# A change to a kernel

A Trainium2 kernel in raw Bass. Each change is traced through the code before it is run; then its result is given, and at the end why.

## The inputs

From the reference program:

~~~python
D_MODEL = 1024
BATCH = 1
SEQ = 128
DEPTH = 4
DEC_BATCH = 1
DEC_SEQ = 256
PAST_LEN = 128
GRID_W = 64
N_MIXERS = 3
N_GMLP_LAYERS = (DEPTH + 2) // 3
N_SSD_LAYERS = (DEPTH + 1) // 3
N_HGRN_LAYERS = DEPTH // 3
ALPHA = (2.0 * DEPTH) ** 0.25
BETA = (8.0 * DEPTH) ** -0.25
LN_EPS = 1e-5
GMLP_CHUNK = 128
GMLP_WIDTH = 2 * D_MODEL
GMLP_GROUPS = 8
GMLP_GROUP_DIM = GMLP_WIDTH // GMLP_GROUPS
SSD_INNER = 2 * D_MODEL
SSD_HEADDIM = 64
SSD_HEADS = SSD_INNER // SSD_HEADDIM
SSD_GROUPS = 4
SSD_STATE = 128
SSD_CONV = 3
SSD_CHUNK = 128
SSD_CONV_DIM = SSD_INNER + 2 * SSD_GROUPS * SSD_STATE
SSD_IN_DIM = SSD_INNER + SSD_CONV_DIM + 2 * SSD_HEADS
HGRN_HEADS = 8
HGRN_KDIM = 128
HGRN_VDIM = D_MODEL // HGRN_HEADS
HGRN_KW = HGRN_HEADS * HGRN_KDIM
HGRN_VW = HGRN_HEADS * HGRN_VDIM
HGRN_CHUNK = 64
HGRN_IN_DIM = 3 * HGRN_KW + 2 * HGRN_VW
N_EXPERTS = 16
N_EXPERT_GROUPS = 4
EXPERTS_PER_GROUP = N_EXPERTS // N_EXPERT_GROUPS
TOP_K = 2
D_EXPERT = 256
~~~

The reference program's inputs, by name, type and shape:

~~~text
x_prompt: float32 [1, 128, 1024]
x_sample: float32 [1, 256, 1024]
state_ssd: float32 [1, 1, 2, 32, 64, 128]
state_hgrn: float32 [1, 1, 2, 8, 128, 128]
c: float32 [1, 1024]
c_ctx: float32 [1024]
w_mod: float32 [4, 1024, 6144]
b_mod: float32 [4, 6144]
ln_g: float32 [4, 2, 1024]
ln_b: float32 [4, 2, 1024]
gmlp_w_in: float32 [2, 1024, 4096]
gmlp_ln_g: float32 [2, 2048]
gmlp_ln_b: float32 [2, 2048]
gmlp_w_s: float32 [2, 8, 128, 128]
gmlp_b_s: float32 [2, 8, 128]
gmlp_w_out: float32 [2, 2048, 1024]
ssd_w_in: float32 [1, 1024, 5184]
ssd_conv_w: float32 [1, 3, 3072]
ssd_conv_b: float32 [1, 3072]
ssd_dt_bias: float32 [1, 2, 32]
ssd_a_log: float32 [1, 2, 32]
ssd_d_skip: float32 [1, 32]
ssd_norm_g: float32 [1, 2048]
ssd_w_out: float32 [1, 2048, 1024]
hgrn_w_in: float32 [1, 1024, 5120]
hgrn_lb_logits: float32 [4, 2, 1024]
hgrn_norm_g: float32 [1, 128]
hgrn_w_out: float32 [1, 1024, 1024]
moe_w_router: float32 [1024, 16]
moe_b_router: float32 [16]
moe_w_gu: float32 [4, 16, 1024, 512]
moe_w_down: float32 [4, 16, 256, 1024]
~~~

## The kernel

This version passes the check below. Parts that the changes do not touch are left out, as marked.

~~~python
import math
from contextlib import ExitStack
import concourse.bass as bass
import numpy as np
from concourse import mybir
F32 = mybir.dt.float32
F32R = mybir.dt.float32r
U32 = mybir.dt.uint32
I32 = mybir.dt.int32
BF16 = mybir.dt.bfloat16
ALU = mybir.AluOpType
ACT = mybir.ActivationFunctionType
AX = mybir.AxisListType
P = 128
D = 1024
KD = D // P
LC, LS = 128, 256
T = LC + LS
NT = T // P
DEPTH = 4
# ... lines 21 to 26 left out
SH, SP_, SG_, SN = 32, 64, 4, 128
SI = SH * SP_
SSD_IN = 2 * SI + 2 * SG_ * SN + 2 * SH
HH = 8
LEVELS = 7
# ... lines 32 to 62 left out
        for _ in range(n):
# ... lines 64 to 88 left out
        for what, _ in moe_order(l):
# ... lines 90 to 92 left out
    slots, fills, before, held, count, narrow, i = [], [], [], {}, [0] * RING, 0, 0
# ... lines 94 to 117 left out
def trunk(nc, A, O):
# ... lines 119 to 122 left out
    nth = [0]
# ... lines 124 to 129 left out
    with ctx:
# ... lines 131 to 155 left out
        ident = fixed("ident", [P, P])
# ... lines 157 to 163 left out
        def ar(name, shape, dt=F32, kb=0.0):
            return at(name, shape, dt, AR + int(kb * KB))
        def yr(name, shape, dt=F32, kb=0.0):
            assert kb * KB + 4 * int(np.prod(shape[1:])) <= 12 * KB, name
            return at(name, shape, dt, yoff + int(kb * KB))
# ... lines 169 to 233 left out
        ctm = ar("ctm", [P, 2, T + 4], F32, 82)
        szt = ar("szt", [P, 2, T], F32, 78)
        sgy = ar("sgy", [P, 2, T], F32, 81)
        ssq = ar("ssq", [P, 2, T], F32, 84)
        srr = ar("srr", [P, T], F32, 87)
        sout = ar("sout", [P, 2, T], F32, 0)
        s0 = yr("s0", [P, 2, 512], F32, 0)
        s1 = yr("s1", [P, 2, 512], F32, 4)
# ... lines 242 to 251 stand in the diff
        att = yr("att", [P, T], F32, 10)
        hs0 = yr("hs0", [P, 2, HH, P], F32, 0)
        hqe = yr("hqe", [P, 2, LS], F32, 8)
        hkh = ar("hkh", [P, 2, P], F32, 82)
        hkt = ar("hkt", [P, 2, P], F32, 83)
        hs1 = ar("hs1", [P, 2, P], F32, 84)
        hsto = [ar("hsto0", [P, P], F32, 75.5), yr("hsto1", [P, P], F32, 11.5)]
        hmask = ar("hmask", [P, T], F32, 86)
        lbt2 = ar("lbt", [P, 96], F32, 75.5)
        hed = ar("hed", [P, 2], F32, 85)
        hon = ar("hon", [P, 2, T], F32, 80)
        hrt = ar("hrt", [P, NT, HH], F32, 83)
        hrr = ar("hrr", [P, NT, HH], F32, 83.25)
        ps = ctx.enter_context(nc.psum_tensor("ps", [P, 8, 512], F32))
        def bank(b):
            return ps[:, b, 0:T]
        raw_in = [sem(f"raw_in{i}") for i in range(RING)]
        hst_out = [sem(f"hst_out{d}") for d in range(2)]
        names = """cols_in x_in consts_set hi_ready lo_ready sub_done w_sub wq_ready mac_step mod_summed mod_read cond_ready
# ... lines 271 to 277 left out
            xdd_ready st_done s1_ready stout_read seg_done seg_ready exp_ready ce_exp ce_ready w_ready ydone y_read
            z_act gz_ready gy_ready gsq_ready syh_ready syl_ready rms_done rms_std
            hgrn_in q_evac f_act k_ready f_ln scan_ready vi_evac u_sub u_exp uw_ready lv_done lv_read
            kh_exp kh_ready khT_done khT_read hst_done hs1_ready qe_exp qe_ready o_done o_read
            hms_done hstd rr_ready bc_done g_evac hg_act gated hon_ready hoh_ready hol_ready hmask_set conv_pad st_out edec_ready lb_act lb_vec""".split()
        S = {n: sem(n) for n in names}
# ... lines 284 to 287 left out
        def _(sp):
            def load(c, src):
                p = held_before[c]
                if p is None:
                    if slot_of[c] >= RAW:
                        sp.wait_ge(S["sub_done"], nth[2 * c])
                elif chunk_rows[p] > 0:
                    sp.wait_ge(S["sub_done"], nth[2 * p] + 2)
                elif chunk_rows[p] == 0:
# ... lines 297 to 299 left out
                fill(c, src)
            def fill(c, src):
                dst = ring[:, slot_of[c], :].rearrange("p (k n) -> p k n", k=src.shape[1])
                sp.dma_start(dst, src).then_inc(raw_in[slot_of[c]], 16)
# ... lines 304 to 318 left out
            for j in range(START_MODS):
                load_mod(0, j)
                if j == 3:
                    sp.dma_start(x[:, :, :], A["x_t"]).then_inc(S["x_in"], 16)
                    sp.dma_start(h32[:, :, 0:LS], A["pos_t"]).then_inc(S["x_in"], 16)
                    sp.dma_start(ident[:, :], A["masks"][:, 0:P]).then_inc(S["x_in"], 16)
                    sp.dma_start(le0[:, :], A["masks"][:, P:2 * P]).then_inc(S["const_in"], 16)
                    sp.dma_start(wrt[:, :, :], A["w_router"].rearrange("(k p) e -> p k e", p=P)).then_inc(S["router_in"], 16)
            for l in range(DEPTH):
# ... lines 328 to 363 left out
                else:
# ... lines 365 to 367 left out
                    sp.dma_start(lvl[:, :, :], A["levels"]).then_inc(S["hgrn_in"], 16)
                    sp.dma_start(hs0[:, :, :, :], A["s_hgrn"]).then_inc(S["hgrn_in"], 16)
# ... lines 370 to 392 left out
            sp.dma_start(O["y_t"], x[:, :, :]).then_inc(S["out_done"], 16)
            sp.wait_ge(S["out_done"], 16)
            sp.wait_ge(S["st_out"], 16 * 2 * SG_)
            for d in range(2):
                sp.wait_ge(hst_out[d], 16 * HH)
        def sb(name, j=0):
            part = places[name]
            return 2 * part[j // 2] + j % 2 if j < 2 * len(part) else 2 * part[-1] + 2 + j - 2 * len(part)
        def end_of_experts(l):
            return 2 * places[l, "D"][-1] + 2
        STATES = ((0, 0), (0, 1), (1, 0), (2, 1))
# ... lines 404 to 408 left out
        def toks(t):
            return slice(t * P, (t + 1) * P)
        def act_ssd(act, l, feed):
            for j in range(24):
                s = sb((l, "xs"), j)
                if j == 0:
                    feed(sb((l, "dt")) + 3)
                    act.wait_ge(S["dt_vec"], 1)
                    act.activation(dtw[:, 2, :], dtw[:, 1, :], ACT.Exp).then_inc(S["dt_act"], 1)
                    act.activation(ea[:, :], c_("alog", 0, 64), ACT.Exp).then_inc(S["dt_act"], 1)
# ... lines 419 to 421 left out
                    act.activation(dend[:, :, :], dend[:, :, :], ACT.Exp).then_inc(S["dt_act"], 1)
                    act.activation(edec[:, :, :], ps[:, 5, 0:NT * 64].rearrange("p (t h) -> p t h", t=NT),
                                   ACT.Exp).then_inc(S["dt_act"], 1)
                    act.wait_ge(S["conv_pad"], 1)
                feed(s + 3)
                act.wait_ge(S["sub_done"], nth[s] + 1)
# ... lines 428 to 430 left out
                act.activation(stg[:, j % 2, LC + 3:T + 3], ps[:, j % 4, LC:T], ACT.Copy).then_inc(S["stage_ready"], 1)
                for i in ([j - 1] if j else []) + ([23] if j == 23 else []):
# ... lines 433 to 435 left out
                    act.activation(dst[:, LC:T], ctm[:, i % 2, LC + 2:T + 2], ACT.Silu).then_inc(S["xbc_ready"], 1)
            feed(sb((l, "z")) + 3)
            for n in range(15):
# ... lines 439 to 441 left out
                act.activation(dst, ps[:, 4 + n % 4, :], ACT.Copy).then_inc(S["xpose_read"], 1)
            for g in range(SG_):
                act.wait_ge(S["cb_done"], g + 1)
                act.activation(cb[:, :, :].rearrange("p t n -> p (t n)"), bank(6 + g % 2), ACT.Copy).then_inc(S["cb_read"], 1)
                for d in range(2):
                    act.wait_ge(S["st_done"], 4 * g + d + 1)
                    act.activation(sce[0][:, d, :, :].rearrange("p a b -> p (a b)"), ps[:, 4 + d, :], ACT.Copy).then_inc(S["stout_read"], 1)
                    act.wait_ge(S["stout_read"], 2 * g + d + 1)
                    act.dma_start(O["n_ssd"][d][:, g * 512:(g + 1) * 512],
                                  sce[0][:, d, :, :].rearrange("p a b -> p (a b)")).then_inc(S["st_out"], 16)
                for u in range(6 * g, 6 * g + 6):
                    t = (u % 6) // 2
                    act.wait_ge(S["seg_ready"], u + 1)
                    act.activation(se[u % 2][:, :, :, :], se[u % 2][:, :, :, :], ACT.Exp).then_inc(S["exp_ready"], 1)
                    if t:
# ... lines 457 to 462 left out
                        act.activation(sce[u % 2][:, :, :, :].rearrange("p d r n -> p d (r n)"),
                                       ps[:, 2 * (u % 2):2 * (u % 2) + 2, :], ACT.Exp).then_inc(S["ce_exp"], 1)
                    if z_of(u) is not None:
                        feed(sb((l, "z"), z_of(u)) + 3)
                    if z_pair(u) is not None:
                        act.wait_ge(S["sub_done"], nth[sb((l, "z"), z_pair(u) + 1)] + 1)
                        act.activation(ps[:, 4:6, 0:T], ps[:, 4:6, 0:T], ACT.Silu).then_inc(S["z_act"], 2)
            for j in range(17):
                if j % 2 == 0 and j < 8:
                    feed(sb((l, "z"), SCAN_Z + j // 2) + 3)
                if j % 2 == 0 and 2 <= j < 10:
                    f = SCAN_Z + j // 2 - 1
                    act.wait_ge(S["sub_done"], nth[sb((l, "z"), f)] + 1)
                    if f >= SCAN_Z + 2:
                        act.wait_ge(S["gz_ready"], f - 1)
                    act.activation(szt[:, f % 2, :], bank(f % 4), ACT.Silu).then_inc(S["z_act"], 1)
                if j:
# ... lines 480 to 484 left out
                    act.activation(syh[:, j - 1, :], sgy[:, (j - 1) % 2, :], ACT.Copy).then_inc(S["syh_ready"], 1)
# ... lines 486 to 507 left out
        def pe_ssd(pe, l, claim, release, full, by_token, out_tiles):
# ... lines 509 to 543 left out
            for n in range(15):
# ... lines 545 to 547 left out
                for i in range(4):
                    src = xs[:, 4 * g + i, toks(t)] if g < 4 else bc[:, i, toks(t)]
# ... lines 550 to 562 left out
            for g in range(SG_):
# ... lines 564 to 580 left out
                for u in range(6 * g, 6 * g + 6):
# ... lines 582 to 591 left out
                    for r in range(4):
                        o = ps[64 * (r % 2):64 * (r % 2) + 64, 6 + u % 2, (r // 2) * P:(r // 2 + 1) * P]
                        hc = slice((4 * q + r) * SP_, (4 * q + r + 1) * SP_)
# ... lines 595 to 599 left out
                    if z_of(u) is not None:
                        f = z_of(u)
                        s = sb((l, "z"), f)
                        pe.wait_ge(S["lo_ready"], nth[s] + 1)
# ... lines 604 to 612 left out
            for j in range(16):
                if j % 2 == 0 and j < 8:
                    f = SCAN_Z + j // 2
                    s = sb((l, "z"), f)
                    pe.wait_ge(S["lo_ready"], nth[s] + 1)
# ... lines 618 to 624 left out
        def dve_ssd(dve, l, link, start_residual, residual, out_chunk_mods, mod_take):
            w3 = lambda n: dtw[:, n, :].rearrange("p (t h) -> p t h", t=NT)
            dve.wait_ge(S["sub_done"], nth[sb((l, "dt"))] + 2)
# ... lines 628 to 646 left out
            dve.tensor_tensor(dend[:, :, :].rearrange("p t h -> p (t h)"), ps[:, 5, 0:NT * 64],
                              acs[:, :, :].rearrange("p t h -> p (t h)"), ALU.subtract).then_inc(S["dt_vec"], 1)
# ... lines 649 to 681 left out
            for g in range(SG_):
# ... lines 683 to 697 left out
                for u in range(6 * g, 6 * g + 6):
# ... lines 699 to 713 left out
                    dve.tensor_tensor(swt[:, :, :], e[:, 0, :, :], cb[:, t, :].unsqueeze(1).to_broadcast([P, 4, P]),
# ... lines 715 to 737 left out
            for m in range(KD):
                out_chunk_mods(l, m, 1)
                dve.wait_ge(S["sub_done"], nth[sb((l, "out"), 2 * m + 1)] + 1)
                link(dve.tensor_tensor(sout[:, m % 2, :], bank(m % 4), srr[:, :], ALU.mult))
# ... lines 742 to 744 left out
        def act_hgrn(act, l, feed):
            feed(sb((l, "q")) + 3)
            act.wait_ge(S["lb_vec"], 1)
            act.activation(lbt2[:, 0:64], lbt2[:, 0:64], ACT.Exp).then_inc(S["lb_act"], 1)
            for j in range(8):
                s = sb((l, "q"), j)
                feed(s + 3)
                act.wait_ge(S["sub_done"], nth[s] + 1)
                act.activation(hq[:, j, :], bank(j % 4), ACT.Copy).then_inc(S["q_evac"], 1)
            for j in range(16):
                s = sb((l, "f"), j)
                feed(s + 3)
                act.wait_ge(S["sub_done"], nth[s] + 1)
                act.activation(hk[:, j // 8, j % 8, :], bank(j % 4), ACT.Sigmoid).then_inc(S["f_act"], 1)
            for c in range(4):
                s = sb((l, "i"), 2 * c)
                feed(s + 3)
                act.wait_ge(S["sub_done"], nth[s] + 2)
                for t in range(NT):
                    ins = act.activation(hv[:, t, c * 256:(c + 1) * 256], ps[:, 3 * (c % 2) + t, 0:256], ACT.Copy)
                ins.then_inc(S["vi_evac"], 1)
                if c < 2:
                    act.wait_ge(S["k_ready"], 8 * (c + 1))
                    act.activation(hf[:, c, :, :], hf[:, c, :, :], ACT.Ln).then_inc(S["f_ln"], 1)
            feed(sb((l, "g")) + 3)
            def head_over(h):
# ... lines 771 to 810 stand in the diff
            act.wait_ge(S["hms_done"], 1)
            act.activation(hrt[:, :, :], ps[:, 2, SUM_COL:SUM_COL + NT * HH].rearrange("p (t h) -> p t h", h=HH), ACT.Sqrt, bias=eps[:, 0:1],
                           scale=1.0 / P).then_inc(S["hstd"], 1)
            act.wait_ge(S["sub_done"], nth[sb((l, "g"), HH - 1)] + 1)
            act.activation(hf[:, 0, HH - 1, :], bank(GATE_BANK), ACT.Silu).then_inc(S["hg_act"], 1)
            for d in range(2):
                act.wait_ge(hst_out[d], 16 * HH)
            for j in range(HH):
                act.wait_ge(S["hon_ready"], j + 1)
                act.activation(hoh[:, j, :], hon[:, j % 2, :], ACT.Copy).then_inc(S["hoh_ready"], 1)
            feed(sb((l, "out")) + 3)
            for m in range(8):
                feed(sb((l, "out"), m + 1) + 3)
        GATE_BANK, SUM_COL = 3, 400
# ... lines 825 to 836 stand in the diff
            pool.memset(hmask[:, :].rearrange("p (t n) -> p t n", t=NT)[:, :, 0:1], 0.0).then_inc(S["hmask_set"], 1)
# ... lines 838 to 860 stand in the diff
                pool.tensor_tensor(hol[:, j, :], hon[:, j % 2, :], hoh[:, j, :].bitcast(F32), ALU.subtract).then_inc(S["hol_ready"], 1)
        def pe_hgrn(pe, l, claim, release, full, by_token, out_tiles, mod_sum, product):
            for part, n, name in (("q", 8, "q_evac"), ("f", 16, "f_act")):
                for j in range(n):
                    s = sb((l, part), j)
                    pe.wait_ge(S["lo_ready"], nth[s] + 1)
                    claim(j % 4, name, j + 1)
                    full(s, bank(j % 4), hh, hl, arrives=("hl_ready", 8 * l) if part == "q" and j == 0 else None)
                    if part == "f" and j == 2 * MOD_GROUP:
                        mod_sum(6 * l + 5)
            for c in range(4):
                s = sb((l, "i"), 2 * c)
                pe.wait_ge(S["lo_ready"], nth[s] + 2)
# ... lines 874 to 883 left out
            def gate_step(h, k):
                s = sb((l, "g"), h)
                if k == 0:
                    pe.wait_ge(S["lo_ready"], nth[s] + 1)
                    if h:
                        pe.wait_ge(S["g_evac"], h)
                w = slice(k * P, (k + 1) * P)
                ins = product(bank(GATE_BANK), whi[:, nth[s] % SPL, w], wlo[:, nth[s] % SPL, w], hh[:, k, :], hl[:, k, :], k == 0, k == KD - 1)
                if k == KD - 1:
                    ins.then_inc(S["sub_done"], 1)
            def square_sums(h):
                pe.wait_ge(S["o_read"], h + 1)
                for t in range(NT):
                    c = SUM_COL + t * HH + h
# ... lines 898 to 941 stand in the diff
                    if t:
# ... lines 943 to 948 stand in the diff
                release[b] = (S[v[0]], v[1])
            pe.wait_ge(S["rr_ready"], 1)
            for h in range(HH):
                claim(h % 4, "hon_ready", h + 1)
                for t in range(NT):
                    ins = pe.matmul(ps[:, h % 4, toks(t)], hrr[:, t, h:h + 1].to_broadcast([P, P]), ident[:, :], start=True, stop=True)
                ins.then_inc(S["bc_done"], 1)
            out_tiles(l, hoh, hol, 1, "hol_ready", 0)
        def dve_hgrn(dve, l, link, start_residual, residual, out_chunk_mods, mod_take, mod_chunk):
# ... lines 958 to 962 left out
            link(dve.tensor_tensor(lbt2[:, 0:64].rearrange("p (i c) -> p i c", i=DEPTH), c_("lbl", 0, 64).rearrange("p (i c) -> p i c", i=DEPTH),
                                   e(4).unsqueeze(1).to_broadcast([P, DEPTH, 16]), ALU.subtract))
# ... lines 965 to 972 left out
            link(dve.tensor_tensor(e(4), e(4), e(0), ALU.subtract))
            link(dve.tensor_scalar(e(5), e(4), -1.0, 1.0, ALU.mult, ALU.add))
            for j in range(16):
# ... lines 976 to 980 left out
                f, k = hf[:, j // 8, j % 8, :], hk[:, j // 8, j % 8, :]
                link(dve.tensor_scalar(f, k, e(5)[:, j:j + 1], e(4)[:, j:j + 1], ALU.mult, ALU.add))
                dve.tensor_scalar(k, f, -1.0, 1.0, ALU.mult, ALU.add).then_inc(S["k_ready"], 1)
            dve.wait_ge(S["hmask_set"], 2)
            for j in range(16):
                dve.wait_ge(S["f_ln"], j // 8 + 1)
                f = hf[:, j // 8, j % 8, :]
                f = f[:, ::-1] if j >= 8 else f
                dve.tensor_tensor_scan(f, hmask[:, :], f, 0.0, ALU.mult, ALU.add).then_inc(S["scan_ready"], 1)
# ... lines 990 to 1049 stand in the diff
                    dve.reciprocal(hrr[:, :, :], hrt[:, :, :]).then_inc(S["rr_ready"], 1)
                dve.wait_ge(S["hg_act"], j + 1)
                dve.wait_ge(S["o_read"], j + 1)
                dve.tensor_tensor(hq[:, j, :], hq[:, j, :], hf[:, 0, j, :], ALU.mult).then_inc(S["gated"], 1)
            for j in range(HH):
                dve.wait_ge(S["gated"], j + 1)
                dve.wait_ge(S["bc_done"], j + 1)
                if j >= 2:
                    dve.wait_ge(S["hol_ready"], j - 1)
                dve.scalar_tensor_tensor(out=hon[:, j % 2, :], in0=hq[:, j, :], scalar=c_("hng", 0), in1=bank(j % 4), op0=ALU.mult,
# ... lines 1060 to 1062 left out
            for m in range(KD):
                out_chunk_mods(l, m, 2)
                dve.wait_ge(S["sub_done"], nth[sb((l, "out"), m)] + 1)
                residual(l, m, bank(m % 4), 16)
                for group in sums_after(l, m):
                    mod_take(group)
        def split_waits(eng, n):
            c = order_of[n] // 2
            chunk_in(eng, c)
            if n >= SPL:
                eng.wait_ge(S["sub_done"], n - SPL + 1)
            for l in range(DEPTH - 1):
                if n == nth[end_of_experts(l)]:
# ... lines 1076 to 1083 left out
        def split_sub(w, s0):
            return w[:, nth[s0] % SPL, :].rearrange("p (k n) -> p k n", k=min(chunk_rows[s0 // 2], KD))
# ... lines 1086 to 1093 left out
        def _(act):
            chain = Chain(act, S["act_step"])
            fed = [0]
            def high(n):
                s0 = order_of[n]
                split_waits(act, n)
                act.activation(split_sub(whi, s0), raw_sub(s0), ACT.Copy).then_inc(S["hi_ready"], 1)
            def feed(upto):
                first = min(upto - SPL + 1, NSUB)
                while fed[0] <= min(nth[first] + SPL - 1, nth[NSUB] - 1) and order_of[fed[0]] // 2 < first // 2 + RAW:
                    high(fed[0])
                    fed[0] += 1
            def layer_norm(q, last=False):
# ... lines 1107 to 1110 left out
                act.activation(std[:, :], bank(5), ACT.Sqrt, bias=eps[:, 0:1]).then_inc(S["std_ready"], 1)
                l, w = q // 2, q % 2
                for k in range(KD):
                    act.wait_ge(S["norm_ready"], 8 * q + k + 1)
                    act.activation(x[:, k, :], y[:, k, :], ACT.Identity, scale=c_("lng", (2 * l + w) * 8 + k),
                                   bias=c_("lnb", (2 * l + w) * 8 + k)).then_inc(S["x_ready"], 1)
                    if w and not last:
                        act.wait_ge(S["h32_ready"], 8 * (q + 1) + k + 1)
                        act.activation(hh[:, k, :], h32[:, k, :], ACT.Copy).then_inc(S["hh_ready"], 1)
            def gmlp(l):
                u = l // 3
                for c in range(8):
                    s = sb((l, "v"), 2 * c)
                    feed(s + 3)
                    act.wait_ge(S["sub_done"], nth[s] + 2)
# ... lines 1126 to 1128 left out
                for t in range(NT):
                    act.wait_ge(S["gstat_done"], 3 * u + t + 1)
                    act.activation(grs[:, t, 0:1], gmv[:, t, 1:2], ACT.Sqrt, bias=eps[:, 0:1]).then_inc(S["gstd_done"], 1)
                def product_high(j):
                    act.wait_ge(S["s32_ready"], 16 * u + j + 1)
                    act.activation(gsh[:, j, :], gs32[:, j % 2, :], ACT.Copy).then_inc(S["sh_ready"], 1)
                for j in range(16):
                    s = sb((l, "u"), j)
                    feed(s + 3)
                    act.wait_ge(S["sub_done"], nth[s] + 1)
                    if j >= 4:
                        act.wait_ge(S["s32_ready"], 16 * u + j - 3)
                    act.activation(gu[:, j % 4, :], bank(j % 4), ACT.Gelu).then_inc(S["u_evac"], 1)
# ... lines 1142 to 1148 left out
            def experts(l):
                n0 = STEPS * l
                def tokens_high(i):
                    act.wait_ge(S["tok_done"], 6 * l + i + 1)
                    act.activation(thi[:, i % NT, (i // NT) * 512:(i // NT) * 512 + 512], ps[:, i % 4, :], ACT.Copy).then_inc(S["thi_ready"], 1)
                def hidden_over(s):
# ... lines 1155 to 1157 left out
                    act.activation(hidt[:, s % 2, :, :].rearrange("p a n -> p (a n)"), ps[:, 2, (s % 2) * DE:(s % 2 + 1) * DE],
                                   ACT.Copy).then_inc(S["hidt_ready"], 1)
                def window_high(w):
                    act.wait_ge(S["moe_used"], used[places[l, "D"][EG * w + EG - 1]])
                    for h in range(2):
                        act.activation(ohi[:, w, 512 * h:512 * h + 512], ps[:, OUT_BANKS[w % 2][h], :], ACT.Copy).then_inc(S["ohi_ready"], 1)
# ... lines 1164 to 1169 left out
                for k in range(KD):
                    act.wait_ge(S["gather_done"], 16 * l + 2 * k + 1)
                    act.activation(xg[:, 0:NG, k, :], ps[:, 2 * (k % 2), :].rearrange("p (w n) -> p w n", n=P), ACT.Copy).then_inc(S["xg_ready"], 1)
                    act.wait_ge(S["gather_done"], 16 * l + 2 * k + 2)
                    act.activation(xg[:, NG:NW, k, :], ps[:, 2 * (k % 2) + 1, 0:(NW - NG) * P].rearrange("p (w n) -> p w n", n=P),
                                   ACT.Copy).then_inc(S["xg_ready"], 1)
# ... lines 1176 to 1188 left out
            for k in range(KD):
                act.wait_ge(S["h32_ready"], k + 1)
                act.activation(hh[:, k, :], h32[:, k, :], ACT.Copy).then_inc(S["hh_ready"], 1)
# ... lines 1192 to 1205 left out
        def _(pool):
            chain = Chain(pool, S["pool_step"])
            fed = [0]
            def low(n):
                s0 = order_of[n]
                pool.wait_ge(S["hi_ready"], n + 1)
                pool.tensor_tensor(split_sub(wlo, s0), raw_sub(s0), split_sub(whi, s0).bitcast(F32),
                                   ALU.subtract).then_inc(S["lo_ready"], 1)
# ... lines 1214 to 1218 left out
            def hidden_low(n):
                for k in range(KD):
                    pool.wait_ge(S["hh_ready"], 8 * n + k + 1)
                    pool.tensor_tensor(hl[:, k, :], h32[:, k, :], hh[:, k, :].bitcast(F32),
                                       ALU.subtract).then_inc(S["hl_ready"], 1)
            def gmlp(l):
                u = l // 3
                for j in range(16):
                    feed(min(sb((l, "u"), j) + 6, sb((l, "u"), 15) + 3))
                    pool.wait_ge(S["sh_ready"], 16 * u + j + 1)
                    pool.tensor_tensor(gsl[:, j, :], gs32[:, j % 2, :], gsh[:, j, :].bitcast(F32),
                                       ALU.subtract).then_inc(S["sl_ready"], 1)
            def experts(l):
                pool.wait_ge(S["sub_done"], nth[2 * places[l, "out"][-1] + 2])
# ... lines 1233 to 1245 left out
            pool.tensor_tensor(below[:, :], le0[:, :], ident[:, :], ALU.subtract).then_inc(S["below_set"], 1)
# ... lines 1247 to 1259 left out
        def _(pe):
# ... lines 1261 to 1269 left out
            def full(s0, out, rhi, rlo, k0=0, first=True, last=True, arrives=None):
# ... lines 1271 to 1276 left out
                ins.then_inc(S["sub_done"], 1)
# ... lines 1278 to 1484 left out
        def _(dve):
# ... lines 1486 to 1594 left out
                    dve.wait_ge(S["sub_done"], nth[sb((l, "out"), 2 * m + 1)] + 1)
# ... lines 1596 to 1724 left out
            for l in range(DEPTH):
# ... lines 1726 to 1731 left out
                more = l + 1 < DEPTH
# ... lines 1733 to 1753 left out
    ar, ac = r[:, None] * freq[None, :], col[:, None] * freq[None, :]
    pos = np.concatenate([np.sin(ar), np.cos(ar), np.sin(ac), np.cos(ac)], -1).astype(np.float32)
    return np.ascontiguousarray(pos.T.reshape(KD, P, LS).transpose(1, 0, 2))
def kernel(**inputs):
# ... lines 1758 to 1788 left out
    O = {k: nc.dram_tensor("o_" + k, s, F32, kind="ExternalOutput").ap() for k, s in outs.items()}
# ... lines 1790 to 1796 left out
~~~

## The check

Each version is built for the chip and then run in the instruction-level simulator with its race detector on. The run must end, and the outputs must be finite and agree with the reference within bounds. A version can fail by a data race, a semaphore race, a deadlock, NaN or inf, wrong values, a read of memory that it has not written, or a refusal by the build. The simulator fills memory that was never written with NaN and refuses most reads of bytes that still belong to an earlier tile.

## Change 1, to the kernel above

~~~diff
--- before.py
+++ after.py
@@ -242,10 +242,12 @@
         xdd = yr("xdd", [P, 2, 512], F32, 8)
         dtw = ar("dtw", [P, 6, NT * 64], F32, 82)
         hq = ar("hq", [P, HH, T], F32, 0)
-        hk = ar("hk", [P, 2, HH, T], F32, 12)
+        span = HH * T
+        hk_flat = ar("hk", [P, 2 * span + P], F32, 12)
+        hf_flat = ar("hf", [P, 2 * span + P], F32, 36)
+        hk, hf = [a[:, 0:2 * span].rearrange("p (d h t) -> p d h t", d=2, h=HH) for a in (hk_flat, hf_flat)]
         hoh = ar("hoh", [P, HH, T], F32R, 12)
         hol = ar("hol", [P, HH, T], F32R, 24)
-        hf = ar("hf", [P, 2, HH, T], F32, 36)
         hv = ar("hv", [P, NT, D], F32, 60)
         lvl = ar("lvl", [P, LEVELS, P], U32, 72)
         uws = [ar("uw0", [P, 2, T], F32, 76), ar("uw1", [P, 2, T], F32, 79), ar("uw2", [P, 2, T], F32, 85.75)]
@@ -771,40 +773,55 @@
                 act.wait_ge(S["o_done"], h + 1)
                 act.activation(hq[:, h, :], bank(2), ACT.Copy)
                 act.activation(hk[:, 1, h, :], bank(2), ACT.Square).then_inc(S["o_read"], 1)
-            for h in range(HH):
-                for j, (t, d) in enumerate(STATES):
-                    n = 4 * h + j
-                    act.wait_ge(S["scan_ready"], 8 + h + 1)
-                    if n >= 2:
-                        act.wait_ge(S["khT_done"], n - 1)
-                    last = t * P + (P - 1 if d == 0 else 0)
-                    act.activation(hkh[:, n % 2, :], hf[:, d, h, toks(t)], ACT.Exp, scale=-1.0,
-                                   bias=hf[:, d, h, last:last + 1]).then_inc(S["kh_exp"], 1)
-                if h:
-                    head_over(h - 1)
-                    act.wait_ge(S["sub_done"], nth[sb((l, "g"), h - 1)] + 1)
-                    act.activation(hf[:, 0, h - 1, :], bank(GATE_BANK), ACT.Copy).then_inc(S["g_evac"], 1)
-                act.activation(hqe[:, :, :], hf[:, :, h, LC:T], ACT.Exp).then_inc(S["qe_exp"], 1)
+            def key_decay(h, i):
+                n, (t, d) = 4 * h + i, STATES[i]
+                act.wait_ge(S["scan_ready"], 8 + h + 1)
+                if n >= 2:
+                    act.wait_ge(S["khT_done"], n - 1)
+                last = t * P + (P - 1 if d == 0 else 0)
+                act.activation(hkh[:, n % 2, :], hf[:, d, h, toks(t)], ACT.Exp, scale=-1.0,
+                               bias=hf[:, d, h, last:last + 1]).then_inc(S["kh_exp"], 1)
+            def state_decay(h):
                 for j in (2, 3):
                     t, d = STATES[j]
                     last = t * P + (P - 1 if d == 0 else 0)
                     if h:
                         act.wait_ge(S["hs1_ready"], 2 * h)
                     act.activation(hed[:, d:d + 1], hf[:, d, h, last:last + 1], ACT.Exp).then_inc(S["edec_ready"], 1)
-                for j in range(2):
-                    act.wait_ge(S["hst_done"], 4 * h + j + 1)
-                    if h:
-                        act.wait_ge(hst_out[j], 16 * h)
-                    act.activation(hsto[j][:, :], ps[:, 6 + j, 0:P], ACT.Copy).then_inc(S["stout_read"], 1)
-                    act.wait_ge(S["stout_read"], 2 * SG_ + 2 * h + j + 1)
-                    act.dma_start(O["n_hgrn"][:, j, h, :], hsto[j][:, :]).then_inc(hst_out[j], 16)
+            def state_out(h, j):
+                act.wait_ge(S["hst_done"], 4 * h + j + 1)
+                if h:
+                    act.wait_ge(hst_out[j], 16 * h)
+                act.activation(hsto[j][:, :], ps[:, 6 + j, 0:P], ACT.Copy).then_inc(S["stout_read"], 1)
+                act.wait_ge(S["stout_read"], 2 * SG_ + 2 * h + j + 1)
+                act.dma_start(O["n_hgrn"][:, j, h, :], hsto[j][:, :]).then_inc(hst_out[j], 16)
+            for i in range(4):
+                key_decay(0, i)
+            state_out(0, 0)
+            state_out(0, 1)
+            for h in range(HH):
+                more = h + 1 < HH
                 for j in range(LEVELS):
                     n = LEVELS * h + j
                     act.wait_ge(S["u_sub"], n + 1)
                     act.wait_ge(S["w_sub"], n + 1)
-                    act.activation(uw_at(h, j + 1)[:, :, :], uw_at(h, j + 1)[:, :, :], ACT.Exp).then_inc(S["u_exp"], 1)
+                    uw = uw_slot(HL * h + j + 1)
+                    act.activation(uw[:, :, :], uw[:, :, :], ACT.Exp).then_inc(S["u_exp"], 1)
+                    if j == 0:
+                        if h:
+                            act.wait_ge(S["sub_done"], nth[sb((l, "g"), h - 1)] + 1)
+                            act.activation(hf[:, 0, h - 1, :], bank(GATE_BANK), ACT.Copy).then_inc(S["g_evac"], 1)
+                        state_decay(h)
+                    if j < 4 and more:
+                        key_decay(h + 1, j)
+                    if j == 2:
+                        if h:
+                            head_over(h - 1)
+                        act.activation(hqe[:, :, :], hf[:, :, h, LC:T], ACT.Exp).then_inc(S["qe_exp"], 1)
                     if h and j == 4:
                         feed(sb((l, "g"), h) + 3)
+                    if j >= 5 and more:
+                        state_out(h + 1, j - 5)
             for j in range(HH - 1):
                 act.activation(hf[:, 0, j, :], hf[:, 0, j, :], ACT.Silu).then_inc(S["hg_act"], 1)
             head_over(HH - 1)
@@ -825,12 +842,25 @@
         OUT_BANKS = ((4, 5), (6, 3))
         def halves(a, j):
             return a.rearrange("p (b two n) -> p b two n", two=2, n=1 << j)
-        def uw_at(h, j):
-            return uws[((LEVELS + 1) * h + j) % 3]
-        def borders(h, j):
-            hw, nb = 1 << j, T // (2 << j)
-            F, G = halves(hf[:, 0, h, :], j), halves(hf[:, 1, h, :], j)
-            return F, G, F[:, :, 0, hw - 1:hw].to_broadcast([P, nb, hw]), G[:, :, 1, 0:1].to_broadcast([P, nb, hw])
+        def two_rows(a, start, stride):
+            return a[:, start:start + 2 * stride].rearrange("p (two y) -> p two y", two=2)
+        def blocks(a, x, j):
+            return a[:, :, x:x + T].rearrange("p two (b x) -> p b two x", x=2 << j)[:, :, :, 0:1 << j]
+        def paired(a, h, j):
+            return blocks(two_rows(a, 0, span + (1 << j)), h * T, j)
+        def crossed(h, j):
+            hw = 1 << j
+            start = max(0, (h + 1) * T + 2 * hw - span)
+            return blocks(two_rows(hf_flat, start, span - hw)[:, ::-1, :], h * T + hw - start, j)
+        def border(h, j, rev=False):
+            a = two_rows(hf_flat, 0, span + 1)
+            a = a[:, ::-1, :] if rev else a
+            a = a[:, :, h * T + (1 << j) - 1:(h + 1) * T:2 << j].rearrange("p two b -> p b two")
+            return a.unsqueeze(3).to_broadcast([P, T // (2 << j), 2, 1 << j])
+        HL = LEVELS + 1
+        NS = HH * HL
+        def uw_slot(n):
+            return uws[n % 3]
         def pool_hgrn(pool, l, feed):
             pool.memset(hmask[:, :], 1.0).then_inc(S["hmask_set"], 1)
             pool.wait_ge(S["hmask_set"], 1)
@@ -838,23 +868,26 @@
             feed(sb((l, "g")) + 3)
             pool.wait_ge(S["scan_ready"], 16)
             pool.wait_ge(S["q_evac"], 8)
-            for h in range(HH):
-                pool.wait_ge(S["qe_exp"], h + 1)
-                pool.tensor_tensor(hqe[:, :, :], hqe[:, :, :], hq[:, h, LC:T].unsqueeze(1).to_broadcast([P, 2, LS]),
-                                   ALU.mult).then_inc(S["qe_ready"], 1)
-                for j in range(LEVELS + 1):
-                    if j < LEVELS:
-                        F, G, rf, rg = borders(h, j)
-                        W = halves(uw_at(h, j + 1)[:, 1, :], j)
-                        if (LEVELS + 1) * h + j >= 2:
-                            pool.wait_ge(S["lv_done"], (LEVELS + 1) * h + j - 1)
-                        pool.tensor_tensor(W[:, :, 1, :], F[:, :, 1, :], rf, ALU.subtract)
-                        pool.tensor_tensor(W[:, :, 0, :], G[:, :, 0, :], rg, ALU.subtract).then_inc(S["w_sub"], 1)
-                    if j:
-                        pool.wait_ge(S["u_exp"], LEVELS * h + j)
-                        W = uw_at(h, j)[:, 1, :]
-                        pool.tensor_tensor(W, W, hq[:, h, :], ALU.mult).then_inc(S["wq_ready"], 1)
-                if h:
+            def decay(n):
+                h, j = divmod(n, LEVELS)
+                g = HL * h + j + 1
+                if g >= 3:
+                    pool.wait_ge(S["lv_done"], g - 2)
+                out = uw_slot(g)[:, 1, :].rearrange("p (b two x) -> p b two x", two=2, x=1 << j)
+                pool.tensor_tensor(out, crossed(h, j), border(h, j, True), ALU.subtract).then_inc(S["w_sub"], 1)
+            decay(0)
+            for n in range(LEVELS * HH):
+                h, j = divmod(n, LEVELS)
+                if n + 1 < LEVELS * HH:
+                    decay(n + 1)
+                pool.wait_ge(S["u_exp"], n + 1)
+                W = uw_slot(HL * h + j + 1)[:, 1, :]
+                pool.tensor_tensor(W, W, hq[:, h, :], ALU.mult).then_inc(S["wq_ready"], 1)
+                if j == 4:
+                    pool.wait_ge(S["qe_exp"], h + 1)
+                    pool.tensor_tensor(hqe[:, :, :], hqe[:, :, :], hq[:, h, LC:T].unsqueeze(1).to_broadcast([P, 2, LS]),
+                                       ALU.mult).then_inc(S["qe_ready"], 1)
+                if h and j == LEVELS - 1:
                     feed(sb((l, "g"), h) + 3)
             for j in range(8):
                 pool.wait_ge(S["hoh_ready"], j + 1)
@@ -898,44 +931,28 @@
                     ins = pe.matmul(ps[:, 2, c:c + 1], hk[:, 1, h, toks(t)], ones[:, 0:1], start=True, stop=True)
                 if h == HH - 1:
                     ins.then_inc(S["hms_done"], 1)
-            for h in range(HH):
-                hc = slice(h * P, (h + 1) * P)
-                def state(j):
-                    n, (t, d) = 4 * h + j, STATES[j]
-                    pe.wait_ge(S["khT_read"], n + 1)
-                    if j >= 2:
-                        pe.wait_ge(S["stout_read"], 2 * SG_ + 2 * h + j - 1)
-                    elif h:
-                        pe.wait_ge(S["hs1_ready"], 2 * h - 1 + j)
-                    pe.matmul(ps[:, 6 + n % 2, 0:P], hkt[:, n % 2, :], hv[:, t, hc], start=True, stop=True).then_inc(S["hst_done"], 1)
-                for j in range(4):
-                    n = 4 * h + j
-                    pe.wait_ge(S["kh_ready"], n + 1)
-                    if n >= 2:
-                        pe.wait_ge(S["khT_read"], n - 1)
-                    pe.transpose(ps[:, 4 + n % 2, 0:P], hkh[:, n % 2, :], ident[:, :]).then_inc(S["khT_done"], 1)
-                    if j:
-                        state(j - 1)
-                state(3)
-                if h:
-                    square_sums(h - 1)
-                for j in range(LEVELS + 1):
-                    n = (LEVELS + 1) * h + j
-                    pe.wait_ge(S["uw_ready"], n + 1)
-                    if j:
-                        pe.wait_ge(S["wq_ready"], LEVELS * h + j)
-                    if n >= 2:
-                        pe.wait_ge(S["lv_read"], n - 1)
-                    for t in range(NT):
-                        rhs = uw_at(h, j)[:, 1, toks(t)] if j else hq[:, h, toks(t)]
-                        ins = pe.matmul(ps[:, n % 2, toks(t)], uw_at(h, j)[:, 0, toks(t)], rhs, start=True, stop=True)
-                    ins.then_inc(S["lv_done"], 1)
-                    gate_step(h, j)
-                pe.wait_ge(S["lv_read"], (LEVELS + 1) * (h + 1))
+            def turn(h, i):
+                n = 4 * h + i
+                pe.wait_ge(S["kh_ready"], n + 1)
+                if n >= 2:
+                    pe.wait_ge(S["khT_read"], n - 1)
+                pe.transpose(ps[:, 4 + n % 2, 0:P], hkh[:, n % 2, :], ident[:, :]).then_inc(S["khT_done"], 1)
+            def state(h, i):
+                n, (t, d) = 4 * h + i, STATES[i]
+                pe.wait_ge(S["khT_read"], n + 1)
+                if i >= 2:
+                    pe.wait_ge(S["stout_read"], 2 * SG_ + 2 * h + i - 1)
+                elif h:
+                    pe.wait_ge(S["hs1_ready"], 2 * h - 1 + i)
+                pe.matmul(ps[:, 6 + n % 2, 0:P], hkt[:, n % 2, :], hv[:, t, h * P:(h + 1) * P], start=True,
+                          stop=True).then_inc(S["hst_done"], 1)
+            def output(h):
+                pe.wait_ge(S["lv_read"], HL * (h + 1))
                 pe.wait_ge(S["qe_ready"], h + 1)
                 pe.wait_ge(S["hs1_ready"], 2 * h + 2)
                 if h:
                     pe.wait_ge(S["o_read"], h)
+                hc = slice(h * P, (h + 1) * P)
                 for t in range(NT):
                     o = ps[:, 2, toks(t)]
                     ins = pe.matmul(o, hv[:, t, hc], att[:, toks(t)], start=True, stop=(t == 0))
@@ -943,6 +960,36 @@
                         pe.matmul(o, hs0[:, 0, h, :] if t == 1 else hs1[:, 0, :], hqe[:, 0, toks(t - 1)], start=False, stop=False)
                         ins = pe.matmul(o, hs1[:, 1, :] if t == 1 else hs0[:, 1, h, :], hqe[:, 1, toks(t - 1)], start=False, stop=True)
                 ins.then_inc(S["o_done"], 1)
+            for i in range(4):
+                turn(0, i)
+                if i:
+                    state(0, i - 1)
+            state(0, 3)
+            for n in range(NS):
+                h, j = divmod(n, HL)
+                pe.wait_ge(S["uw_ready"], n + 1)
+                if j:
+                    pe.wait_ge(S["wq_ready"], LEVELS * h + j)
+                if n >= 2:
+                    pe.wait_ge(S["lv_read"], n - 1)
+                for t in range(NT):
+                    rhs = uw_slot(n)[:, 1, toks(t)] if j else hq[:, h, toks(t)]
+                    ins = pe.matmul(ps[:, n % 2, toks(t)], uw_slot(n)[:, 0, toks(t)], rhs, start=True, stop=True)
+                ins.then_inc(S["lv_done"], 1)
+                if j == 0 and h:
+                    state(h, 3)
+                    output(h - 1)
+                gate_step(h, j)
+                if j == 4 and h:
+                    square_sums(h - 1)
+                if h + 1 < HH:
+                    if 2 <= j <= 5:
+                        turn(h + 1, j - 2)
+                    if 4 <= j <= 5:
+                        state(h + 1, j - 4)
+                    if j == 7:
+                        state(h + 1, 2)
+            output(HH - 1)
             square_sums(HH - 1)
             for b, v in ((0, ("lv_read", 64)), (1, ("lv_read", 64)), (2, ("hstd", 1)), (3, ("hg_act", HH)),
                          (4, ("khT_read", 32)), (5, ("khT_read", 32)), (6, ("hs1_ready", 16)), (7, ("hs1_ready", 16))):
@@ -990,60 +1037,72 @@
             dve.wait_ge(S["scan_ready"], 16)
             dve.wait_ge(S["hgrn_in"], 32)
             dve.wait_ge(S["q_evac"], 8)
-            for h in range(HH):
-                for j in range(4):
-                    n, (t, d) = 4 * h + j, STATES[j]
-                    dve.wait_ge(S["kh_exp"], n + 1)
-                    dve.tensor_tensor(hkh[:, n % 2, :], hkh[:, n % 2, :], hk[:, d, h, toks(t)], ALU.mult).then_inc(S["kh_ready"], 1)
-                    dve.wait_ge(S["khT_done"], n + 1)
-                    if n >= 2:
-                        dve.wait_ge(S["hst_done"], n - 1)
-                    dve.tensor_copy(hkt[:, n % 2, :], ps[:, 4 + n % 2, 0:P]).then_inc(S["khT_read"], 1)
-                if h:
-                    dve.wait_ge(S["o_done"], h)
-                for j in (2, 3):
-                    t, d = STATES[j]
-                    last = t * P + (P - 1 if d == 0 else 0)
-                    dve.wait_ge(S["edec_ready"], 2 * h + j - 1)
-                    dve.wait_ge(S["hst_done"], 4 * h + j + 1)
-                    dve.scalar_tensor_tensor(out=hs1[:, d, :], in0=hs0[:, d, h, :], scalar=hed[:, d:d + 1], in1=ps[:, 6 + j % 2, 0:P],
-                                             op0=ALU.mult, op1=ALU.add).then_inc(S["hs1_ready"], 1)
-                kf, kb = hk[:, 0, h, :], hk[:, 1, h, :]
-                def differences(j):
-                    F, G, rf, rg = borders(h, j)
-                    U = halves(uw_at(h, j + 1)[:, 0, :], j)
-                    if (LEVELS + 1) * h + j >= 2:
-                        dve.wait_ge(S["lv_done"], (LEVELS + 1) * h + j - 1)
-                    dve.tensor_tensor(U[:, :, 0, :], rf, F[:, :, 0, :], ALU.subtract)
-                    dve.tensor_tensor(U[:, :, 1, :], rg, G[:, :, 1, :], ALU.subtract).then_inc(S["u_sub"], 1)
-                def keys(j):
-                    n = LEVELS * h + j
-                    U = uw_at(h, j + 1)[:, 0, :]
-                    dve.wait_ge(S["u_exp"], n + 1)
-                    dve.tensor_tensor(halves(U, j)[:, :, 0, :], halves(U, j)[:, :, 0, :], halves(kf, j)[:, :, 0, :], ALU.mult)
-                    dve.tensor_tensor(halves(U, j)[:, :, 1, :], halves(U, j)[:, :, 1, :], halves(kb, j)[:, :, 1, :],
-                                      ALU.mult).then_inc(S["uw_ready"], 1)
-                a3 = att[:, :].rearrange("p (t n) -> p t n", t=NT)
-                def pick(j):
-                    n = (LEVELS + 1) * h + j
-                    dve.wait_ge(S["lv_done"], n + 1)
-                    dve.wait_ge(S["lv_read"], n)
-                    src = bank(n % 2).rearrange("p (t n) -> p t n", t=NT)
-                    if j == 0:
-                        ins = dve.tensor_tensor(a3, src, ident[:, :].unsqueeze(1).to_broadcast([P, NT, P]), ALU.mult)
-                    else:
-                        ins = dve.copy_predicated(a3, lvl[:, j - 1, :].unsqueeze(1).to_broadcast([P, NT, P]), src)
-                    ins.then_inc(S["lv_read"], 1)
-                if h:
-                    dve.wait_ge(S["lv_done"], (LEVELS + 1) * h)
-                dve.tensor_tensor(uw_at(h, 0)[:, 0, :], kf, kb, ALU.add).then_inc(S["uw_ready"], 1)
-                differences(0)
-                for j in range(LEVELS):
-                    if j + 1 < LEVELS:
-                        differences(j + 1)
-                    keys(j)
-                    pick(j)
-                pick(LEVELS)
+            def key(h, i):
+                n, (t, d) = 4 * h + i, STATES[i]
+                dve.wait_ge(S["kh_exp"], n + 1)
+                dve.tensor_tensor(hkh[:, n % 2, :], hkh[:, n % 2, :], hk[:, d, h, toks(t)], ALU.mult).then_inc(S["kh_ready"], 1)
+            def key_turned(h, i):
+                n = 4 * h + i
+                dve.wait_ge(S["khT_done"], n + 1)
+                if n >= 2:
+                    dve.wait_ge(S["hst_done"], n - 1)
+                dve.tensor_copy(hkt[:, n % 2, :], ps[:, 4 + n % 2, 0:P]).then_inc(S["khT_read"], 1)
+            def carry(h, i):
+                t, d = STATES[i]
+                dve.wait_ge(S["edec_ready"], 2 * h + i - 1)
+                dve.wait_ge(S["hst_done"], 4 * h + i + 1)
+                dve.scalar_tensor_tensor(out=hs1[:, d, :], in0=hs0[:, d, h, :], scalar=hed[:, d:d + 1], in1=ps[:, 6 + i % 2, 0:P],
+                                         op0=ALU.mult, op1=ALU.add).then_inc(S["hs1_ready"], 1)
+            def produce(g):
+                h, j = divmod(g, HL)
+                if j:
+                    if g >= 3:
+                        dve.wait_ge(S["lv_done"], g - 2)
+                    out = uw_slot(g)[:, 0, :].rearrange("p (b two x) -> p b two x", two=2, x=1 << (j - 1))
+                    dve.tensor_tensor(out, border(h, j - 1), paired(hf_flat, h, j - 1), ALU.subtract).then_inc(S["u_sub"], 1)
+            def complete(g):
+                h, j = divmod(g, HL)
+                out = uw_slot(g)[:, 0, :]
+                if j:
+                    dve.wait_ge(S["u_exp"], LEVELS * h + j)
+                    out = out.rearrange("p (b two x) -> p b two x", two=2, x=1 << (j - 1))
+                    dve.tensor_tensor(out, out, paired(hk_flat, h, j - 1), ALU.mult).then_inc(S["uw_ready"], 1)
+                else:
+                    if g >= 3:
+                        dve.wait_ge(S["lv_done"], g - 2)
+                    dve.tensor_tensor(out, hk[:, 0, h, :], hk[:, 1, h, :], ALU.add).then_inc(S["uw_ready"], 1)
+            a3 = att[:, :].rearrange("p (t n) -> p t n", t=NT)
+            def pick(g):
+                h, j = divmod(g, HL)
+                dve.wait_ge(S["lv_done"], g + 1)
+                dve.wait_ge(S["lv_read"], g)
+                src = bank(g % 2).rearrange("p (t n) -> p t n", t=NT)
+                if j == 0:
+                    if h:
+                        dve.wait_ge(S["o_done"], h)
+                    ins = dve.tensor_tensor(a3, src, ident[:, :].unsqueeze(1).to_broadcast([P, NT, P]), ALU.mult)
+                else:
+                    ins = dve.copy_predicated(a3, lvl[:, j - 1, :].unsqueeze(1).to_broadcast([P, NT, P]), src)
+                ins.then_inc(S["lv_read"], 1)
+            for i in range(4):
+                key(0, i)
+                key_turned(0, i)
+            produce(1)
+            complete(0)
+            for g in range(NS):
+                h, j = divmod(g, HL)
+                if g + 2 < NS:
+                    produce(g + 2)
+                if g + 1 < NS:
+                    complete(g + 1)
+                if j in (1, 2):
+                    carry(h, j + 1)
+                if h + 1 < HH:
+                    if 3 <= j <= 6:
+                        key_turned(h + 1, j - 3)
+                    if 1 <= j <= 4:
+                        key(h + 1, j - 1)
+                pick(g)
             for j in range(HH):
                 if j == HH - 1:
                     dve.wait_ge(S["hstd"], 1)
~~~

### Trace

1. Hunks in the diff's order.
- Buffers: `hk` and `hf` become views of `hk_flat` (12 KB) and `hf_flat` (36 KB), each with P extra floats.
- ACT: helpers `key_decay`, `state_decay`, `state_out`; head h+1's keys and states move into head h's levels. Touches `hkh`, `hed`, `hqe`, `hsto`, banks 2, 3, 6, 7.
- Helpers: `two_rows`, `blocks`, `paired`, `crossed`, `border`, `uw_slot`; HL=8, NS=64.
- Pool: `decay` is one instruction per level, issued one ahead; the `hqe` multiply moves to j==4.
- PE: `turn`, `state`, `output` interleaved with 64 level products.
- DVE: `key`, `key_turned`, `carry`, `produce`, `complete`, `pick`.

2. Space. span = 8*384 = 3072 and each flat is 6272 floats = 25088 bytes. `hk_flat` covers 12 to 36.5 KB and `hf_flat` 36 to 60.5 KB, so their tails lie on `hf` and `hv`. The question is whether any access reaches a tail. `hk, hf` take `0:2 * span`. `paired` at j=6 forms two rows of 3136, total 6272, exactly the tensor. For h=7, row 1 starts at 3136+2688=5824; the blocks start 128 apart with 64 elements, so the last ends at 5824+256+64=6144=2*span. No tail element is read.

3. `paired` values. Row 0 gives hT+b*2hw+[0,hw), the first half of F. Row 1 gives span+hT+hw+b*2hw, the second half of G. These are the halves the removed `F[:, :, 0, :]` and `G[:, :, 1, :]` named. The shape is [P, b, 2, hw], as in `out`.

4. `border`. Rows have stride 3073. The slice starts at hT+hw-1 with step 2hw; at j=6 it yields 63, 191, 319, three entries for T/128=3. Row 1 lands on span+hT+hw, G's element 0 of its second half. At j=0 there are 192 entries. Both match the old `rf` and `rg`.

5. `crossed`. Is `start` large enough for the slice and small enough for the tensor? h=7, j=6: start=3072+128-3072=128, stride 3008, x=2688+64-128=2624; x+T=3008 fits exactly. End = 128+6016=6144. Row 0 is 128+2624=2752=hT+hw (F's second half); row 1 is 128+3008+2624=5760=span+hT (G's first half). After `[:, ::-1, :]` G comes first, as does the reversed `border`. h=0, j=0: start=0, x=1; row 0 at 1, row 1 at 3071+1=3072. Correct.

6. Operand legality. Each `tensor_tensor` pattern has partition plus at most three free dims; steps such as -3008 and 3136 fit 16 bits. The Trainium skill, in the page on DVE scalar operands and state, calls the tensor-tensor layout three 3-D patterns, so three free dims fit. All inputs start at partition 0, and Pool touches only SBUF.

7. Slots. `uw_slot(g)` reuses g-3. `produce` and `complete` (j==0) wait `lv_done >= g-2`, and `decay` does likewise, which means product g-3 is finished. g=9: at least 7, products 0 to 6. The removed `lv_done >= 8h` before slot 8h is thus replaced. uw2 (85.75 KB) overlays `hmask` (86 KB); its writers follow `scan_ready >= 16`. ACT exponentiates only after both `u_sub` and `w_sub` reach n+1.

8. Prologue, h=0. ACT: four `key_decay`s, the last waiting `khT_done >= 2`. PE: turn 0, turn 1, state 0, turn 2, state 1, turn 3, state 2, state 3. State 2 needs `stout_read >= 9`, from `state_out(0, 0)`, which needs `hst_done >= 1`. `key_turned(0,3)` needs `khT_done >= 4` and `hst_done >= 2`. All progress.

9. Middle head, looking for a cycle. ACT level 0 needs `u_sub >= 7h+1`, issued at DVE g=8h-1, then `sub_done` of gate h-1, finished at PE n=8h-1. PE at n=8h: `state(h,3)` needs `key_turned(h,3)` from g=8h-2 and `state_out(h,1)` from the previous ACT level 6. `output(h-1)` needs `lv_read >= 8h`, given by pick(8h-1), which precedes everything that waits `o_done >= h`. Gate step 0 needs `g_evac >= h`, from ACT level 0. No cycle there.

10. ACT level 2 issues `u_exp` first, then `key_decay(h+1,2)` waits `khT_done >= 4h+5`: the turn at PE n=8h+2. That needs `kh_ready >= 4h+5` from DVE g=8h+1, whose `complete(8h+2)` needs `u_exp >= 7h+2`, ACT level 1. Closed. Level 3 waits `khT_done >= 4h+6`, PE n=8h+3, requiring only `u_exp >= 7h+3`, level 2. DVE at g=8h+5 needs `khT_done >= 4h+7` and `hst_done >= 4h+5`, both from PE n=8h+4; g=8h+6 needs 4h+8 and 4h+6, from n=8h+5. ACT levels 5 and 6 need `hst_done` 4h+5 and 4h+6. PE n=8h+7 needs `stout_read >= 8+2(h+1)+1`, level 5. No wait looks forward.

11. Removed DVE wait `o_done >= h` before `hs1`: does `carry` now overwrite `hs1` while PE reads it? `pick(8h)` holds `if h: dve.wait_ge(S["o_done"], h)` and `carry` first runs at g=8h+1, so the wait precedes it. The same wait guards `att`.

12. `hqe`: ACT rewrites it at level 2, after `head_over(h - 1)` waits `o_done >= h`. Pool multiplies after `qe_exp >= h+1`, and PE waits `qe_ready >= h+1`. `head_over` writes `hq[h-1]` and `hk[1,h-1]`; every reader is behind that `o_done`, since PE consumed `qe_ready`, all `uw_ready` and all `wq_ready` of head h-1.

13. `hf[:, 0, h - 1, :]` receives the gate at level 0. Readers from Pool and DVE fed products up to n=8h-1, before `sub_done`. Head h's strided reads skip these bytes: row 0 starts at hT. During head h, `hk[1,h-1]` lies between the two rows that `paired(hk_flat, h, .)` reads, but no element coincides.

14. PSUM. The skill's PSUM page asks for guarding by bank × quadrant. Banks 0/1: PE waits `lv_read >= n-1`, DVE `lv_done`. Bank 2: `square_sums(h - 1)` waits `o_read >= h`, `output(h)` the same. Banks 4/5: `khT_read >= n-1`. Bank 6: state 0 of h+1 waits `hs1_ready >= 2h+1`, state 2 waits `stout_read`; bank 7 follows with 2h+2. A `square_sums` start clears bank 2's bits only between output groups.

15. Rings of two: `hkh` waits `khT_done >= n-1`, `hkt` waits `hst_done >= n-1`, `hed` waits `hs1_ready >= 2h`, `hsto` waits `hst_out`. Order 4h+i is kept on all four engines.

16. Weights: ACT still feeds at j==4. Pool feeds after the last level of head h, the same place in its sequence. SPL and `feed` on Pool stand in omitted lines, but the demands are unchanged.

17. End. Totals are lv_read 64, khT_read 32, hs1_ready 16, u_exp 56. `output(7)` waits `o_read >= 7`, from head 7 level 2; `head_over(7)` follows the loop and then `square_sums(7)`. Final totals match the release table.

18. Weighing: no race, cycle or wrong address was found. The riskiest new access is `crossed` at h=7, j=6, closed by `start = max(0, (h + 1) * T + 2 * hw - span)`; the riskiest moved write is `hs1`, closed by the `o_done` wait in `pick`. The forecast is that the version passes, with residual doubt about how finely the race detector treats widely strided patterns.

Verdict before the run: it passes the check (chance of passing: 87 in 100).

### Result

The version passed the check. It also gave the right result on a Trainium2 chip.

## Why change 1 passed

A near version read memory that it had not written, or went out of bounds:

~~~text
RuntimeError: Attempt to read data for sbuf tensor hfw0_0_161 (id: 119) accessed memory that's potentially conflicting with
  - hf_145 (line 140, 
~~~

From that version to this one:

~~~diff
--- before.py
+++ after.py
@@ -243,14 +243,11 @@
         dtw = ar("dtw", [P, 6, NT * 64], F32, 82)
         hq = ar("hq", [P, HH, T], F32, 0)
-        hk = ar("hk", [P, 2, HH, T], F32, 12)
+        span = HH * T
+        hk_flat = ar("hk", [P, 2 * span + P], F32, 12)
+        hf_flat = ar("hf", [P, 2 * span + P], F32, 36)
+        hk, hf = [a[:, 0:2 * span].rearrange("p (d h t) -> p d h t", d=2, h=HH) for a in (hk_flat, hf_flat)]
         hoh = ar("hoh", [P, HH, T], F32R, 12)
         hol = ar("hol", [P, HH, T], F32R, 24)
-        hf = ar("hf", [P, 2, HH, T], F32, 36)
         hv = ar("hv", [P, NT, D], F32, 60)
-        span = HH * T
-        hkd = [ar(f"hkd{j}", [P, 2, span + (1 << j)], F32, 12) for j in range(LEVELS)]
-        hfd = [ar(f"hfd{j}", [P, 2, span + (1 << j)], F32, 36) for j in range(LEVELS)]
-        hfw = [[ar(f"hfw{j}_{i}", [P, 2, span - (1 << j)], F32, 36 + i * max(8, 2 << j) / 256) for j in range(LEVELS)] for i in range(2)]
-        hfr = ar("hfr", [P, 2, span + 1], F32, 36)
         lvl = ar("lvl", [P, LEVELS, P], U32, 72)
         uws = [ar("uw0", [P, 2, T], F32, 76), ar("uw1", [P, 2, T], F32, 79), ar("uw2", [P, 2, T], F32, 85.75)]
@@ -846,12 +843,17 @@
         def halves(a, j):
             return a.rearrange("p (b two n) -> p b two n", two=2, n=1 << j)
+        def two_rows(a, start, stride):
+            return a[:, start:start + 2 * stride].rearrange("p (two y) -> p two y", two=2)
+        def blocks(a, x, j):
+            return a[:, :, x:x + T].rearrange("p two (b x) -> p b two x", x=2 << j)[:, :, :, 0:1 << j]
         def paired(a, h, j):
-            return a[j][:, :, h * T:(h + 1) * T].rearrange("p two (b x) -> p b two x", x=2 << j)[:, :, :, 0:1 << j]
+            return blocks(two_rows(a, 0, span + (1 << j)), h * T, j)
         def crossed(h, j):
-            i, hw = h // (HH // 2), 1 << j
-            x0 = h * T + hw - i * max(8, 2 * hw)
-            return hfw[i][j][:, ::-1, x0:x0 + T].rearrange("p two (b x) -> p b two x", x=2 * hw)[:, :, :, 0:hw]
+            hw = 1 << j
+            start = max(0, (h + 1) * T + 2 * hw - span)
+            return blocks(two_rows(hf_flat, start, span - hw)[:, ::-1, :], h * T + hw - start, j)
         def border(h, j, rev=False):
-            a = hfr[:, ::-1, :] if rev else hfr[:, :, :]
+            a = two_rows(hf_flat, 0, span + 1)
+            a = a[:, ::-1, :] if rev else a
             a = a[:, :, h * T + (1 << j) - 1:(h + 1) * T:2 << j].rearrange("p two b -> p b two")
             return a.unsqueeze(3).to_broadcast([P, T // (2 << j), 2, 1 << j])
@@ -1058,5 +1060,5 @@
                         dve.wait_ge(S["lv_done"], g - 2)
                     out = uw_slot(g)[:, 0, :].rearrange("p (b two x) -> p b two x", two=2, x=1 << (j - 1))
-                    dve.tensor_tensor(out, border(h, j - 1), paired(hfd, h, j - 1), ALU.subtract).then_inc(S["u_sub"], 1)
+                    dve.tensor_tensor(out, border(h, j - 1), paired(hf_flat, h, j - 1), ALU.subtract).then_inc(S["u_sub"], 1)
             def complete(g):
                 h, j = divmod(g, HL)
@@ -1065,5 +1067,5 @@
                     dve.wait_ge(S["u_exp"], LEVELS * h + j)
                     out = out.rearrange("p (b two x) -> p b two x", two=2, x=1 << (j - 1))
-                    dve.tensor_tensor(out, out, paired(hkd, h, j - 1), ALU.mult).then_inc(S["uw_ready"], 1)
+                    dve.tensor_tensor(out, out, paired(hk_flat, h, j - 1), ALU.mult).then_inc(S["uw_ready"], 1)
                 else:
                     if g >= 3:
~~~

The easiest place to break was the name under which strided reads reach `hf` and `hk`. The one-instruction `paired`, `crossed` and `border` reads need rows 3072 ± `1 << j` or 3073 elements apart, which the plain [P, 2, HH, T] shape does not give. The near version made extra tensors over the same bytes: `hfd`, `hkd`, `hfr` and `hfw`. Only `hf` and `hk` were ever written, so the simulator refused the read: `hfw0_0_161` conflicts with `hf_145`. The message names the tensors but not the instruction; it is likely Pool's `decay(0)`, which reads through `crossed(0, 0)`.

The rule comes from the message: the simulator refuses most reads, through one SBUF tensor, of bytes written under another laid over them. Here `hk, hf = [a[:, 0:2 * span].rearrange(...)` and `two_rows(a, start, stride)` are both views of `hk_flat` or `hf_flat`, so writer and reader share one tensor.

The P extra floats give `paired` at j=6 its 2*3136 = 6272 elements. The `start` in `crossed` keeps its slice inside: at h=7, j=6 it covers 128 to 6144. The tails overlap `hf` and `hv`, but no selected element lies there, since the last one read ends at 6144.

The trace in hindsight. The forecast was right. Steps 2 to 5 decided the addresses, and steps 7 to 15 the order; their wait values and offsets recount correctly. Step 1 notes that `hk` and `hf` become views, but no step asks whether reader and writer share a tensor, the point on which the near version failed.

Step 10 is false in "requiring only `u_exp >= 7h+3`": PE at n=8h+3 also needs `wq_ready` 7h+3, `lv_read` 8h+2 and, for the turn, `kh_ready` 4h+6. All come from earlier work, so no cycle follows.

Step 15 is false in "on all four engines": the order 4h+i exists only on ACT, PE and DVE, since Pool issues nothing in that sequence. The ring waits it lists are right.

Step 16 is false in "the same place in its sequence": `decay(7h+7)`, of the next head, now precedes Pool's feed. That step also leans on left-out feed lines.

The pass settles step 18's doubt about strided patterns for this kernel.

To carry over. When strided reads are merged by reshaping a buffer, check that every new access pattern is a view of the tensor that the writers use, not a second tensor at the same address. Then compute the last selected element against the overlapping neighbour.
